# A change to a kernel

A Trainium2 kernel in Tile for eight cores. Each change is traced through the code before it is run; then its result is given, and at the end why.

## The inputs

From the reference program:

~~~python
D_MODEL = 1024
BATCH = 1
SEQ = 512
DEPTH = 1
CONV_DIM = 512
CONV_WIDTH = 3
N_HEADS = 16
N_KV_HEADS = 4
HEAD_DIM = 64
GROUP = N_HEADS // N_KV_HEADS
CMP_LEN = 32
CMP_STRIDE = 16
CMP_HIDDEN = 256
SEL_LEN = 64
SEL_TOP = 16
WINDOW = 512
Q_BLOCK = 64
N_NSA_BRANCHES = 3
D_FF = -(-8 * D_MODEL // (3 * 256)) * 256
EPS = 1e-6
Q_COLS = N_HEADS * HEAD_DIM
KV_COLS = N_KV_HEADS * HEAD_DIM
IN_SIZES = (CONV_DIM, CONV_DIM, CONV_DIM, Q_COLS,
            KV_COLS, KV_COLS, KV_COLS, KV_COLS, KV_COLS, KV_COLS,
            N_NSA_BRANCHES * N_HEADS, D_MODEL, D_MODEL)
IN_COLS = sum(IN_SIZES)
kernel_name = "hybrid_shortconv_nsa_gated_merge"
_drawn_inputs = setup_float32
def setup_float32(seed: int = 0) -> dict:
    key = jax.random.key(0)
    ks = jax.random.split(key, 20)
    L = DEPTH
    nrm = lambda k, shape, fan_in: jax.random.normal(k, shape, jnp.float32) * (fan_in ** -0.5)
    gain = lambda k, shape: 1.0 + 0.05 * jax.random.normal(k, shape, jnp.float32)
    return {
        "x": jax.random.normal(ks[0], (BATCH, SEQ, D_MODEL), jnp.float32),
        "w_in": nrm(ks[1], (L, D_MODEL, IN_COLS), D_MODEL),
        "conv_w": nrm(ks[2], (L, CONV_WIDTH, CONV_DIM), CONV_WIDTH),
        "w_conv_out": nrm(ks[3], (L, CONV_DIM, D_MODEL), CONV_DIM),
        "cmp_pos_k": 0.1 * jax.random.normal(ks[4], (L, CMP_LEN, HEAD_DIM), jnp.float32),
        "cmp_w1_k": nrm(ks[5], (L, CMP_LEN * HEAD_DIM, CMP_HIDDEN), CMP_LEN * HEAD_DIM),
        "cmp_w2_k": nrm(ks[6], (L, CMP_HIDDEN, HEAD_DIM), CMP_HIDDEN),
        "cmp_pos_v": 0.1 * jax.random.normal(ks[7], (L, CMP_LEN, HEAD_DIM), jnp.float32),
        "cmp_w1_v": nrm(ks[8], (L, CMP_LEN * HEAD_DIM, CMP_HIDDEN), CMP_LEN * HEAD_DIM),
        "cmp_w2_v": nrm(ks[9], (L, CMP_HIDDEN, HEAD_DIM), CMP_HIDDEN),
        "w_attn_out": nrm(ks[10], (L, Q_COLS, D_MODEL), Q_COLS),
        "w_o": nrm(ks[11], (L, D_MODEL, D_MODEL), D_MODEL),
        "g_mix": gain(ks[12], (L, D_MODEL)),
        "g_ffn": gain(ks[13], (L, D_MODEL)),
        "w_gate": nrm(ks[14], (L, D_MODEL, D_FF), D_MODEL),
        "w_up": nrm(ks[15], (L, D_MODEL, D_FF), D_MODEL),
        "w_down": nrm(ks[16], (L, D_FF, D_MODEL), D_FF),
        "g_final": gain(ks[17], (D_MODEL,)),
    }
def setup_float32(seed=0):
    import zlib
    import numpy as np
    out = dict(_drawn_inputs(seed))
    spreads = {}
    factors = {'cmp_pos_k': 32.685, 'cmp_pos_v': 3.527}
    for name, (base, spread) in spreads.items():
        noise = np.random.default_rng([zlib.crc32(name.encode()), seed]).standard_normal(out[name].shape)
        drawn = base * np.exp(spread * noise) if base else spread * noise
        out[name] = __import__('jax').numpy.asarray(drawn.astype(out[name].dtype))
    for name, factor in factors.items():
        out[name] = (out[name] * factor).astype(out[name].dtype)
    return out
def setup_inputs():
    return {k: jnp.asarray(v).astype(jnp.bfloat16) for k, v in setup_float32(0).items()}
~~~

## The kernel

This version passes the check below. Parts that the changes do not touch are left out, as marked.

~~~python
from concourse import mybir
import concourse.bass as bass
from concourse.libnrt import PhysicalAddress, get_dma_mask_from_physical, logical_to_physical_core_id
from concourse.masks import make_identity, make_causal_mask
ACT = mybir.ActivationFunctionType
ALU = mybir.AluOpType
AX = mybir.AxisListType
BF = mybir.dt.bfloat16
F32 = mybir.dt.float32
I32 = mybir.dt.int32
ALL8 = ("core_a", "core_b", "hbm")
G8 = [list(range(8))]
EPS = 1e-6
NEG = -1.0e30
def input_shard_spec():
    return {
        "w_gate": (None, None, ALL8),
        "w_up": (None, None, ALL8),
        "w_down": (None, ALL8, None),
    }
def kernel(tc, ins, outs):
    nc = tc.nc
# ... lines 23 to 25 left out
    PE, DVE, SC, GP, SP = nc.tensor, nc.vector, nc.scalar, nc.gpsimd, nc.sync
    pid = nc.partition_id()
    kvh = pid // 2
    with tc.sbuf_pool(name="cst", bufs=1) as C, tc.sbuf_pool(name="wk", bufs=2) as W, \
            tc.sbuf_pool(name="tiny", bufs=4) as T, \
            tc.psum_pool(name="p2", bufs=2) as P, tc.psum_pool(name="p1", bufs=1) as P1:
        def bank(tag, shape=(128, 512), dt=F32):
            return (P if tag in ("pp", "s", "st") else P1).tile(list(shape), dt, name="b_" + tag, tag=tag)
        gm = C.tile([8, 128], BF, name="gm")
        gf = C.tile([8, 128], BF, name="gf")
        pos = C.tile([32, 128], BF, name="pos")
        xtt = C.tile([128, 4, 1024], BF, name="xtt", tag="xt")
        xt = [xtt[:, t, :] for t in range(4)]
        def wload(dst, start, n):
            SP.dma_start(out=dst, in_=win[0, :, bass.ds(start, n)].rearrange("(k p) f -> p k f", p=128))
        wq = C.tile([128, 8, 128], BF, name="wq", tag="x_a")
        wkk = C.tile([128, 8, 128], BF, name="wkk", tag="x_b")
        wvg = C.tile([128, 8, 134], BF, name="wvg")
        wg48 = C.tile([128, 8, 48], BF, name="wg48")
        wcv = C.tile([128, 8, 128], BF, name="wcv", tag="x_c")
        wbhc = C.tile([128, 8, 192], BF, name="wbhc")
        wgc = C.tile([128, 8, 128], BF, name="wgc", tag="x_e")
        wga = C.tile([128, 8, 128], BF, name="wga", tag="x_f")
        w1 = [C.tile([128, 16, 256], BF, name=f"w1{n}", tag=f"w1{n}") for n in "kv"]
        w2 = [C.tile([128, 2, 64], BF, name=f"w2{n}") for n in "kv"]
        for t in range(3):
            SP.dma_start(out=xt[t], in_=x[0, 128 * t:128 * (t + 1), :])
        wload(wkk[:, :, 0:64], 3072 + kvh * 64, 64)
        wload(wkk[:, :, 64:128], 3584 + kvh * 64, 64)
        xn = C.tile([128, 512], BF, name="xn")
        rr0 = C.tile([128, 64], F32, name="rr0")
        R = C.tile([128, 8, 64], F32, name="R")
        cw = C.tile([64, 3], BF, name="cw")
        wco = C.tile([128, 4, 1024], BF, name="wco")
        xo = C.tile([128, 512], BF, name="xo")
        wao = C.tile([128, 8, 1024], BF, name="wao")
        wo = C.tile([128, 8, 1024], BF, name="wo")
        wg = C.tile([128, 8, 352], BF, name="wg")
        wu = C.tile([128, 8, 352], BF, name="wu")
        wd = C.tile([128, 3, 1024], BF, name="wd")
        gfin = C.tile([128, 256], BF, name="gfin")
        idn = C.tile([128, 128], BF, name="idn")
        warm = C.tile([128, 1], F32, name="warm")
        epst = C.tile([128, 1], F32, name="epst")
        onesf = C.tile([128, 128], F32, name="onesf")
        onesb = C.tile([128, 128], BF, name="onesb")
        one1 = C.tile([1, 1], F32, name="one1")
        cm = C.tile([128, 128], BF, name="cm")
        kaug = [C.tile([128, 512], BF, name=f"kaug{b}") for b in range(2)]
        qaug = [C.tile([128, 512], BF, name=f"qaug{h}") for h in range(2)]
        vaug = C.tile([128, 2, 4, 65], BF, name="vaug")
        mc = C.tile([128, 4, 32], F32, name="mc")
        vcb = C.tile([64, 128], BF, name="vcb")
        upad = C.tile([64, 514], BF, name="upad")
        quad = C.tile([128, 4, 32], F32, name="quad")
        pairf = C.tile([128, 64], F32, name="pairf")
        def periodic(ap, period, value):
            GP.memset(ap, 0.0)
            for o in range(0, 128, period):
                GP.affine_select(out=ap, in_=ap, compare_op=ALU.not_equal, fill=value, base=-o,
                                 pattern=[[0, n] for n in ap.shape[1:-1]] + [[-1, period]], channel_multiplier=1)
        gmT = C.tile([128, 8], F32, name="gmT")
        gfT = C.tile([128, 8], F32, name="gfT")
        posT = C.tile([128, 32], BF, name="posT")
        nT = C.tile([128, 8, 512], BF, name="nT", tag="big0")
        oT = C.tile([128, 8, 64], BF, name="oT")
        bcv = C.tile([64, 8, 64], BF, name="bcv")
        Gc = C.tile([128, 8, 64], BF, name="Gc")
        Ga = C.tile([128, 8, 64], BF, name="Ga")
        oA = C.tile([128, 8, 64], BF, name="oA")
        bA = C.tile([64, 8, 64], BF, name="bA")
        GcA = C.tile([128, 8, 64], BF, name="GcA")
        GaA = C.tile([128, 8, 64], BF, name="GaA")
        perm = lambda ap: ap.rearrange("p (t s a) -> p t s a", t=4, s=8)
        own = lambda ap: ap.rearrange("p s (t a) -> p t s a", t=4)
        def behind(tiles, ap):
            for t in tiles:
                DVE.tensor_copy(t, ap)
        with tc.manual_schedule(engines={mybir.EngineType.PE, mybir.EngineType.DVE, mybir.EngineType.Activation, mybir.EngineType.Pool, mybir.EngineType.SP}):
            with tc.collective(replica_groups=G8, shared_outs=[bA[:], GcA[:], oA[:], GaA[:], R[:]], sems=5) as cc:
                DVE.memset(epst[:], EPS)
                SC.activation(warm[:], epst[:], ACT.Sqrt)
                SC.dma_start(out=gm[:], in_=ins["g_mix"][0, :].rearrange("(k p) -> k p", p=128))
                apid = nc.scalar.partition_id()
                for hf in range(2):
                    SC.dma_start(out=xn[64 * hf:64 * hf + 64, :], in_=x[0, bass.ds(apid * 64, 64), 512 * hf:512 * hf + 512])
                SC.dma_start(out=xt[3], in_=x[0, 384:512, :])
                dumb = C.tile([128, 128], BF, name="dumb")
                DVE.memset(dumb[:], 0.0)
                DVE.memset(onesf[:], 1.0 / 1024)
                DVE.memset(onesb[:], 1.0 / 1024)
                DVE.memset(one1[:], 1.0)
                for b in range(2):
                    DVE.memset(qaug[b][64:128, :], 0.0)
# ... lines 120 to 123 left out
                dum = bank("o")
                def spin(n):
                    for _ in range(n):
                        PE.matmul(dum[:, 0:128], lhsT=dumb[:], rhs=dumb[:], start=True, stop=True)
                spin(18)
                pg = bank("m", (128, 64), BF)
                PE.transpose(pg[:, 0:8], gm[:], idn[0:8, 0:8])
                DVE.tensor_copy(gmT[:], pg[:, 0:8])
                spin(4)
                jk2 = C.tile([128, 512], BF, name="jk2")
                ssn = C.tile([128, 1], F32, name="ssn")
                dsn = C.tile([128, 64], F32, name="dsn")
                pss = bank("m", (128, 68))
                for t in range(4):
                    pt = [bank("pp", (128, 5, 128), BF), bank("s", (128, 3, 128), BF)]
                    for k in (0, 5, 1, 6, 2, 7, 3, 4):
                        PE.transpose(pt[k // 5][:, k % 5, :], xt[t][:, 128 * k:128 * k + 128], idn[:])
                    for k in range(5, 8):
                        SC.activation(nT[:, k, 128 * t:128 * t + 128], pt[1][:, k - 5, :], ACT.Copy, scale=gmT[:, k:k + 1])
                    DVE.tensor_tensor(nT[:, 0:5, 128 * t:128 * t + 128], pt[0][:], gmT[:, 0:5].unsqueeze(2).to_broadcast([128, 5, 128]), op=ALU.mult)
                    if t == 1:
                        SC.activation(jk2[:], xn[:], ACT.Square, accum_out=ssn[:])
                    elif t == 2:
                        DVE.tensor_scalar(dsn[:], pairf[:], ssn[:], None, op0=ALU.mult)
                        PE.matmul(pss[:, 0:64], lhsT=onesf[:], rhs=dsn[:], start=True, stop=True)
                        SC.activation(rr0[:], pss[:, 0:64], ACT.Sqrt, bias=epst[:])
                        DVE.reciprocal(rr0[:], rr0[:])
                        inc = cc.remote_dma_broadcast_einops(R[:], rr0[:], remote_sem=cc.sems[4], repeat="R p f -> S p R f")
                        cc.wait_inc(cc.sems[4], inc, acquire=[R[:]])
                        behind((wq[0:1, 0, 0:1],), rr0[0:1, 0:1])
                SC.activation(warm[:], epst[:], ACT.Exp)
                wload(wq[:], 1536 + pid * 128, 128)
                wload(wcv[:, :, 0:64], 2560 + kvh * 64, 64)
                wload(wcv[:, :, 64:128], 2816 + kvh * 64, 64)
                wload(wvg[:, :, 0:64], 3328 + kvh * 64, 64)
                wload(wvg[:, :, 64:128], 3840 + kvh * 64, 64)
                wload(wg48[:], 4096, 48)
                SP.dma_start(out=gf[:], in_=ins["g_ffn"][0, :].rearrange("(k p) -> k p", p=128))
                SP.dma_start(out=pos[0:16, :], in_=ins["cmp_pos_k"][0].rearrange("(j p) d -> j (p d)", p=2))
# ... lines 163 to 181 left out
                def load_wo(hf):
                    SP.dma_start(out=wo[:, 4 * hf:4 * hf + 4, :], in_=ins["w_o"][0, 512 * hf:512 * hf + 512, :].rearrange("(r p) f -> p r f", p=128))
# ... lines 184 to 192 left out
                def proj(w, m):
                    ps = bank("pp")
                    for k in range(8):
                        PE.matmul(ps[0:m, :], lhsT=w[:, k, :], rhs=nT[:, k, :], start=(k == 0), stop=(k == 7))
                    return ps
                def mul(out, a, b):
                    DVE.tensor_tensor(out, a, b, op=ALU.mult)
# ... lines 200 to 207 left out
                for t in range(4):
                    PE.matmul(prv[:, t:t + 1], lhsT=Rn[0:1, 128 * t:128 * t + 128], rhs=one1[:], start=True, stop=True)
                rv = C.tile([128, 4], F32, name="rv")
                rh = C.tile([128, 4], F32, name="rh")
                DVE.tensor_copy(rv[:], prv[:])
                DVE.tensor_scalar(rh[:], prv[:], 0.5, None, op0=ALU.mult)
                DVE.tensor_copy(wvg[:, :, 128:134].rearrange("p k (b h) -> p k b h", h=2),
                                wg48[:].rearrange("p k (b h) -> p k b h", h=16)[:, :, :, bass.ds(2 * pid, 2)])
                periodic(quad[:], 32, 1.0 / 1024)
                msum = C.tile([128, 2, 32], BF, name="msum")
                GP.memset(msum[:], 0.0)
                for t in range(2):
                    for r in range(8):
                        GP.affine_select(out=msum[:, t, 16 * t:16 * t + 16], in_=msum[:, t, 16 * t:16 * t + 16], compare_op=ALU.not_equal, fill=1.0,
                                         base=-16 * r, pattern=[[-1, 16]], channel_multiplier=1)
                R2 = C.tile([64, 512], F32, name="R2")
                GP.tensor_tensor(R2[:], Rn[0:64, :], Rn[0:64, :], op=ALU.mult)
                blk = [C.tile([128, 16, 32], BF, name=f"blk{n}") for n in "kv"]
                gat = C.tile([128, 4, 6], F32, name="gat")
                negm = [C.tile([128, 4, 2], BF, name=f"negm{h}") for h in range(2)]
                osum = C.tile([128, 4, 128], F32, name="osum")
                osb = C.tile([128, 4, 128], BF, name="osb")
                obc = C.tile([128, 4, 2, 64], F32, name="obc")
                kcm = C.tile([64, 32], BF, name="kcm")
                ge = C.tile([128, 4, 32], BF, name="ge")
                z = C.tile([128, 4, 32], F32, name="z")
                pce = C.tile([128, 4, 2, 32], BF, name="pce")
                ic = C.tile([128, 4, 2], F32, name="ic")
                def stage_cv():
                    ps = bank("pp")
                    for k in range(8):
                        PE.matmul(ps[:], lhsT=wcv[:, k, :], rhs=nT[:, k, :], start=(k == 0), stop=(k == 7))
                        yield
                    cvt = C.tile([128, 512], BF, name="cvt")
                    mul(cvt[:], ps[:], Rn)
                    for i in range(2):
                        src = cvt[64 * i:64 * i + 64, :]
                        for p in range(2):
                            for jj in range(2):
                                ap = src[:, 16 * jj:16 * jj + 496].rearrange("d (n j p) -> d j n p", j=8, p=2)[:, :, :, p]
                                (SC.copy if jj and i == 0 else GP.tensor_copy)(blk[i][64 * p:64 * p + 64, 8 * jj:8 * jj + 8, 0:31], ap)
                def stage_v():
                    for t2 in range(2):
                        pv = bank("mo"[t2], (128, 2, 134))
                        for t in range(2):
                            for k in range(8):
                                tt = 2 * t2 + t
                                PE.matmul(pv[:, t, :], lhsT=nT[:, k, 128 * tt:128 * tt + 128], rhs=wvg[:, k, :], start=(k == 0), stop=(k == 7))
                                if k % 4 == 3:
                                    yield
                        for t in range(2):
                            tt = 2 * t2 + t
                            SC.activation(vaug[:, :, tt, 0:64], pv[:, t, 0:128].rearrange("p (b d) -> p b d", b=2), ACT.Copy, scale=rv[:, tt:tt + 1])
                            SC.activation(gat[:, tt, :], pv[:, t, 128:134], ACT.Tanh, scale=rh[:, tt:tt + 1])
                    DVE.tensor_scalar(gat[:], gat[:], 0.5, 0.5, op0=ALU.mult, op1=ALU.add)
                cwf = C.tile([64, 3], F32, name="cwf")
                dcw = C.tile([64, 3, 64], BF, name="dcw")
                bA2 = C.tile([128, 4, 64], BF, name="bA2")
                hs = C.tile([128, 512], BF, name="hs")
                bs = C.tile([64, 512], BF, name="bs")
                u0 = C.tile([64, 512], F32, name="u0")
                def stage_h():
                    ph = bank("pp")
                    for k in range(8):
                        PE.matmul(ph[:], lhsT=wbhc[:, k, 0:128], rhs=nT[:, k, :], start=(k == 0), stop=(k == 7))
                        yield
                    SC.copy(hs[64:128, :], ph[64:128, :])
                    mul(bs[:], ph[0:64, :], Rn[0:64, :])
                    GP.tensor_copy(cwf[:], cw[:])
                    for k in range(3):
                        GP.tensor_scalar(dcw[:, k, :], idn[0:64, 0:64], cwf[:, k:k + 1], None, op0=ALU.mult)
                def stage_conv():
                    pc = bank("pp")
                    for k in range(8):
                        PE.matmul(pc[:], lhsT=wbhc[:, k, 64:192], rhs=nT[:, k, :], start=(k == 0), stop=(k == 7))
                        yield
                    mul(u0[:], pc[64:128, :], hs[64:128, :])
                    GP.tensor_tensor(upad[:, 2:514], u0[:], R2[:], op=ALU.mult)
                def stage_taps():
                    pcv = bank("pp")
                    for k in range(3):
                        PE.matmul(pcv[0:64, :], lhsT=dcw[:, k, :], rhs=upad[:, k:k + 512], start=(k == 0), stop=(k == 2))
                    yield
                    mul(own(bcv[:]), perm(pcv[0:64, :]), perm(bs[:]))
                    swap(0, bA, bcv)
                def stage_yconv():
                    b2 = bA[:].rearrange("p (j o) f -> p j o f", o=2)
                    for o in range(2):
                        DVE.tensor_copy(bA2[64 * o:64 * o + 64], b2[:, :, o])
                    for c in range(8):
                        for r in range(4):
                            PE.matmul(yc[:, c, :], lhsT=wco[:, r, 128 * c:128 * c + 128], rhs=bA2[:, r, :], start=(r == 0), stop=(r == 3))
                        if c % 2:
                            yield
                xoT = C.tile([128, 2, 4, 64], BF, name="xoT")
                def stage_xo():
                    pxo = bank("pp", (128, 4, 2, 64), BF)
                    for c in range(4):
                        PE.transpose(pxo[:, c].rearrange("p h i -> p (h i)"), xo[:, 128 * c:128 * c + 128], idn[:])
                    SC.copy(xoT[:].rearrange("p h c i -> p c h i"), pxo[:])
                    yield
                def stage_gate(w, dst, i, far):
                    ps = bank("pp")
                    for k in range(8):
                        PE.matmul(ps[:], lhsT=w[:, k, :], rhs=nT[:, k, :], start=(k == 0), stop=(k == 7))
                        yield
                    tg = W.tile([128, 512], F32, name="tg")
                    mul(tg[:], ps[:], Rn)
                    yield
                    SC.activation(tg[:], tg[:], ACT.Tanh, scale=0.5)
                    yield
                    DVE.tensor_scalar(own(dst[:]), perm(tg[:]), 0.5, 0.5, op0=ALU.mult, op1=ALU.add)
                    swap(i, far, dst)
                def stage_pos():
                    pg2 = bank("m", (128, 64), BF)
                    PE.transpose(pg2[:, 0:8], gf[:], idn[0:8, 0:8])
                    PE.transpose(pg2[:, 32:64], pos[:], idn[0:32, 0:32])
                    DVE.tensor_copy(gfT[:], pg2[:, 0:8])
                    DVE.tensor_copy(posT[:], pg2[:, 32:64])
                    for i in range(2):
                        GP.tensor_copy(blk[i][:, :, 31:32], posT[:, 16 * i:16 * i + 16].unsqueeze(2))
                    yield
                def stage_hid(i):
                    pc = bank("mo"[i], (128, 2, 32))
                    for hc in range(2):
                        for j in range(16):
                            PE.matmul(pc[:, hc, :], lhsT=w1[i][:, j, 128 * hc:128 * hc + 128], rhs=blk[i][:, j, :], start=(j == 0), stop=(j == 15))
                            if j % 8 == 7:
                                yield
                    pcb = T.tile([128, 2], F32, name="pcb")
                    DVE.tensor_copy(pcb[:], pc[:, :, 31])
                    DVE.tensor_tensor(z[:, 2 * i:2 * i + 2, :], pc[:], pcb[:].unsqueeze(2).to_broadcast([128, 2, 32]), op=ALU.add)
                def stage_gelu():
                    z2 = C.tile([128, 4, 32], F32, name="z2")
                    mul(z2[:], z[:], z[:])
                    DVE.tensor_scalar(z2[:], z2[:], 0.044715, 1.0, op0=ALU.mult, op1=ALU.add)
                    mul(z2[:], z2[:], z[:])
                    yield
                    yield
                    yield
                    th = C.tile([128, 4, 32], F32, name="th")
                    SC.activation(th[:], z2[:], ACT.Tanh, scale=0.7978845608028654)
                    yield
                    DVE.scalar_tensor_tensor(ge[:], in0=th[:], scalar=1.0, in1=z[:], op0=ALU.add, op1=ALU.mult)
                    ge2 = C.tile([128, 2, 2, 32], BF, name="ge2")
                    for d in range(2):
                        GP.tensor_copy(ge2[:, :, d, :], ge[:, 2:4, :])
                    yield
                    yield
                    pk = bank("m", (64, 128))
                    for hc in range(2):
                        PE.matmul(pk[:, 0:32], lhsT=w2[0][:, hc, :], rhs=ge[:, hc, :], start=(hc == 0), stop=(hc == 1))
                    for hc in range(2):
                        PE.matmul(pk[:, 64:128], lhsT=ge2[:, hc, :, :].rearrange("p a b -> p (a b)"), rhs=w2[1][:, hc, :], start=(hc == 0), stop=(hc == 1))
                    SC.activation(kcm[:], pk[:, 0:32], ACT.Copy, scale=0.5)
                    SC.activation(vcb[0:32, 0:64], pk[0:32, 64:128], ACT.Copy, scale=0.5)
                    SC.activation(vcb[32:64, 64:128], pk[32:64, 64:128], ACT.Copy, scale=0.5)
                    yield
                    yield
                def stage_cscore():
                    sc = bank("o", (128, 4, 2, 32))
                    for t in range(4):
                        for h in range(2):
                            PE.matmul(sc[:, t, h, :], lhsT=qaug[h][0:64, 128 * t:128 * t + 128], rhs=kcm[:], start=True, stop=True)
                    yield
                    sm = C.tile([128, 4, 2, 32], F32, name="sm")
                    DVE.tensor_tensor(sm[:], sc[:], mc[:].unsqueeze(2).to_broadcast([128, 4, 2, 32]), op=ALU.add)
                    mx = C.tile([128, 4, 2], F32, name="mxc")
                    DVE.tensor_reduce(mx[:], sm[:], axis=AX.X, op=ALU.max)
                    DVE.tensor_scalar(mx[:], mx[:], -1.0e20, None, op0=ALU.max)
                    DVE.tensor_tensor(sm[:], sm[:], mx[:].unsqueeze(3).to_broadcast([128, 4, 2, 32]), op=ALU.subtract)
                    yield
                    yield
                    yield
                    SC.activation(pce[:], sm[:], ACT.Exp, scale=0.125)
                    yield
                    pct = bank("m", (64, 512), BF)
                    for t in range(4):
                        PE.transpose(pct[:, 128 * t:128 * t + 128], pce[:, t].rearrange("p h n -> p (h n)"), idn[:])
                    dc = C.tile([128, 4, 2], F32, name="dc")
                    DVE.tensor_reduce(dc[:], pce[:], axis=AX.X, op=ALU.add)
                    DVE.tensor_scalar(ic[:], dc[:], 1e-30, None, op0=ALU.max)
                    DVE.reciprocal(ic[:], ic[:])
                    mul(ic[:], ic[:], gat[:, :, 0:2])
                    yield
                    pcs = C.tile([64, 512], BF, name="pcs")
                    SC.copy(pcs[:], pct[:])
                    yield
                    yield
                    oc = bank("o", (128, 4, 2, 64))
                    for t in range(4):
                        PE.matmul(oc[:, t].rearrange("p h d -> p (h d)"), lhsT=pcs[:, 128 * t:128 * t + 128], rhs=vcb[:], start=True, stop=True)
                    yield
                    mul(obc[:], oc[:], ic[:].unsqueeze(3).to_broadcast([128, 4, 2, 64]))
                    yield
                def both(a, b):
                    live = [iter(a), iter(b)]
                    while live:
                        for g in list(live):
                            try:
                                next(g)
                            except StopIteration:
                                live.remove(g)
                                continue
                            yield
                def chain(*gs):
                    for g in gs:
                        yield from g
                def splice(g, n, h):
                    g = iter(g)
                    for _ in range(n):
                        next(g)
                        yield
                    yield from h
                    yield from g
                def row_max(h, nf, hook=None):
                    mt = T.tile([128, 4, 2], F32, name="mt")
                    for t in range(4):
                        n = 128 * (t + 1)
                        nb = 2 if t < 2 else 1
                        for b0 in range(0, 2, nb):
                            s = bank("s", (128, nb, 512 // nb))
                            for bi in range(nb):
                                PE.matmul(s[:, bi, 0:n], lhsT=qaug[h][:, n - 128:n], rhs=kaug[b0 + bi][:, 0:n], start=True, stop=False)
                                PE.matmul(s[:, bi, n - 128:n], lhsT=idn[:], rhs=cm[:], start=False, stop=True)
                            DVE.tensor_reduce(mt[:, t, b0:b0 + nb], s[:, :, 0:n], axis=AX.X, op=ALU.max)
                            fill(nf)
                        if t == 1 and hook:
                            hook()
                    DVE.tensor_scalar(negm[h][:], mt[:], -1.0, None, op0=ALU.mult)
                def put_max(h):
                    nm = bank("s", (66, 512), BF)
                    for t in range(4):
                        PE.transpose(nm[64:66, 128 * t:128 * t + 128], negm[h][:, t, :], idn[:])
                    SC.copy(qaug[h][64:66, :], nm[64:66, :])
                def scores(h, b, fills):
                    pts = []
                    for j in range(4):
                        st = bank("st")
                        n = 512 - 128 * j
                        PE.matmul(st[:, 0:n], lhsT=kaug[b][:, 128 * j:128 * j + 128], rhs=qaug[h][:, 128 * j:512], start=True, stop=True)
                        pt = W.tile([128, 512], BF, name=f"pt{j}")
                        SC.activation(pt[:, 0:n], st[:, 0:n], ACT.Exp, scale=0.125)
                        GP.affine_select(out=pt[:, 0:128], in_=pt[:, 0:128], compare_op=ALU.is_ge, fill=0.0, base=0, pattern=[[1, 128]], channel_multiplier=-1)
                        pts.append(pt)
                        fill(fills[j])
                    return pts
                def weigh(h, b, pts):
                    o = bank("s", (128, 4, 65))
                    for t in range(4):
                        for j in range(t + 1):
                            PE.matmul(o[:, t, :], lhsT=pts[j][:, 128 * (t - j):128 * (t - j) + 128], rhs=vaug[:, b, j, :], start=(j == 0), stop=(j == t))
                    ir = T.tile([128, 4], F32, name="ir")
                    DVE.tensor_scalar(ir[:], o[:, :, 64], 1e-30, None, op0=ALU.max)
                    DVE.reciprocal(ir[:], ir[:])
                    mul(ir[:], ir[:], gat[:, :, 2 * (b + 1) + h])
                    irb = ir[:].unsqueeze(2).to_broadcast([128, 4, 64])
                    hsl = slice(64 * h, 64 * h + 64)
                    if b == 0:
                        mul(osum[:, :, hsl], o[:, :, 0:64], irb)
                    else:
                        ob = W.tile([128, 4, 64], F32, name="ob")
                        mul(ob[:], o[:, :, 0:64], irb)
                        (DVE if h else GP).tensor_tensor((osb if h else osum)[:, :, hsl], osum[:, :, hsl], ob[:], op=ALU.add)
                def swap(i, d, s):
                    inc = cc.remote_dma_broadcast_einops(d[:], s[:], remote_sem=cc.sems[i], rearrange="R p S f -> S p R f")
                    cc.wait_inc(cc.sems[i], inc, acquire=[d[:]])
                work = chain(stage_cv(), stage_v(), stage_pos(),
                             both(chain(stage_h(), stage_conv(), splice(stage_gate(wgc, Gc, 1, GcA), 5, stage_taps()), stage_xo(), stage_gate(wga, Ga, 3, GaA)),
                                  chain(stage_hid(0), stage_hid(1), stage_gelu(), stage_cscore())))
                def fill(n):
                    for _ in range(n):
                        next(work, None)
                fill(8)
                row_max(0, 1)
                row_max(1, 2, lambda: put_max(0))
                p00 = scores(0, 0, (3, 4, 3, 3))
                put_max(1)
                p01 = scores(0, 1, (3, 4, 3, 3))
                weigh(0, 0, p00)
                p10 = scores(1, 0, (3, 4, 3, 3))
                weigh(0, 1, p01)
                p11 = scores(1, 1, (3, 4, 3, 3))
                weigh(1, 0, p10)
                GP.tensor_tensor(osum[:, :, 64:128], osum[:, :, 64:128], obc[:, :, 1, :], op=ALU.add)
                GP.tensor_tensor(osb[:, :, 0:64], osum[:, :, 0:64], obc[:, :, 0, :], op=ALU.add)
                weigh(1, 1, p11)
                yc = bank("pp", (128, 8, 64))
                m1 = C.tile([128, 8, 64], F32, name="m1", tag="x_a")
                fill(100)
                work = stage_yconv()
                fill(2)
                pot = bank("m", (128, 512), BF)
                for t in range(4):
                    PE.transpose(pot[:, 128 * t:128 * t + 128], osb[:, t, :], idn[:])
                DVE.tensor_copy(own(oT[:]), perm(pot[:]))
                swap(2, oA, oT)
                behind((wo[0:1, 4, 0:1], wg[0:1, 0, 0:1]), oT[0:1, 0, 0:1])
                load_wo(1)
                SP.dma_start(out=wg[:], in_=ins["w_gate"][0].rearrange("(k p) f -> p k f", p=128))
                fill(100)
                mul(m1[:], yc[:], GcA[:])
                SC.activation(warm[:], epst[:], ACT.Sqrt)
                dum = bank("o")
                spin(24)
            cols = ((0, 2), (2, 4), (4, 8))
            phT = [bank(tag, (128, b - a, 64)) for tag, (a, b) in zip(("m", "o", "st"), cols)]
            for p, (a, b) in zip(phT, cols):
                PE.matmul(p[:].rearrange("p c i -> p (c i)"), lhsT=idn[:], rhs=xoT[:].rearrange("p h c i -> p (h c) i")[:, a:b, :].rearrange("p c i -> p (c i)"), start=True, stop=False)
            mix = C.tile([128, 8, 64], BF, name="mix")
            m2 = C.tile([128, 8, 64], F32, name="m2", tag="x_b")
            for ch in range(4):
                ya = bank("s", (128, 2, 64))
                cs = slice(2 * ch, 2 * ch + 2)
                for c in range(2):
                    for r in range(8):
                        col = 128 * (2 * ch + c)
                        PE.matmul(ya[:, c, :], lhsT=wao[:, r, col:col + 128], rhs=oA[:, r, :], start=(r == 0), stop=(r == 7))
                mul(m2[:, cs, :], ya[:], GaA[:, cs, :])
                DVE.tensor_tensor(mix[:, cs, :], m1[:, cs, :], m2[:, cs, :], op=ALU.add)
            def out_proj(i, k0, k1):
                a, b = cols[i]
                for c in range(a, b):
                    for k in range(k0, k1):
                        PE.matmul(phT[i][:, c - a, :], lhsT=wo[:, k, 128 * c:128 * c + 128], rhs=mix[:, k, :], start=False, stop=(k == 7 and c == b - 1))
            for i, k0, k1 in ((0, 0, 6), (1, 0, 4), (0, 6, 8), (1, 4, 8), (2, 0, 8)):
                out_proj(i, k0, k1)
            gh = [C.tile([128, b - a, 64], BF, name=f"gh{i}") for i, (a, b) in enumerate(cols)]
            N2 = [C.tile([128, b - a, 8, 64], BF, name=f"N2{i}", tag=("w1k", "w1v", "N2c")[i]) for i, (a, b) in enumerate(cols)]
            rr = C.tile([128, 64], F32, name="rr")
            RR = C.tile([128, 8, 64], F32, name="RR", tag="x_c")
            rtok = C.tile([128, 4], F32, name="rtok")
            hT = [C.tile([128, 8, 64], BF, name=f"hT{i}") for i in range(2)]
            sqT = C.tile([128, 8, 64], BF, name="sqT")
            for i, (a, b) in enumerate(cols):
                mul(gh[i][:], phT[i][:], gfT[:, a:b].unsqueeze(2).to_broadcast([128, b - a, 64]))
                SC.activation(sqT[:, a:b], phT[i][:], ACT.Square)
            for i, (a, b) in enumerate(cols):
                SC.copy(hT[0][:, a:b], phT[i][:])
# ... lines 547 to 553 left out
            act = C.tile([128, 3, 512], BF, name="act")
            Dtt = C.tile([128, 4, 1024], BF, name="Dtt", tag="xt")
            RS = C.tile([128, 4, 1024], BF, name="RS")
            FA = C.tile([128, 4, 1024], BF, name="FA", tag="big0")
            FO = [C.tile([128, 256], BF, name=f"FO{i}") for i in range(3)]
# ... lines 559 to 561 left out
            def gate_up(i, j, g):
                w = wu if g else wg
                a, b = cols[i]
                if i == 0:
                    gps[j, g] = bank(gtag[3 * g + j])
                for k in range(a, b):
                    PE.matmul(gps[j, g][0:ms[j], :], lhsT=w[:, k, 128 * j:128 * j + ms[j]],
                              rhs=N2[i][:, k - a].rearrange("p r i -> p (r i)"), start=(k == 0), stop=(k == 7))
            with tc.collective(replica_groups=G8, shared_outs=[n[:] for n in N2] + [RR[:]], sems=4) as cc:
                for i in range(3):
                    i0 = cc.remote_dma_broadcast_einops(N2[i][:], gh[i][:], remote_sem=cc.sems[i], repeat="R p c f -> S p c R f")
                    cc.wait_inc(cc.sems[i], i0, acquire=[N2[i][:]])
                pss = bank("pp", (128, 64))
                for c in range(8):
                    PE.matmul(pss[:], lhsT=onesb[:], rhs=sqT[:, c, :], start=(c == 0), stop=(c == 7))
                SC.activation(rr[:], pss[:], ACT.Sqrt, bias=epst[:])
                DVE.reciprocal(rr[:], rr[:])
                SC.activation(warm[:], rr[:, 0:1], ACT.Silu)
                i2 = cc.remote_dma_broadcast_einops(RR[:], rr[:], remote_sem=cc.sems[3], repeat="R p f -> S p R f")
                cc.wait_inc(cc.sems[3], i2, acquire=[RR[:]])
                for i in range(2):
                    for j in range(3):
                        gate_up(i, j, 0)
            rrow = C.tile([1, 4, 8, 16], F32, name="rrow")
            GP.tensor_copy(rrow[:].rearrange("o t r a -> o r t a"), RR[0:1].rearrange("o r (t a) -> o r t a", t=4))
            GP.memset(FA[:], 0.0)
            pr = lambda ap: ap.rearrange("p (s t a) -> p s t a", s=8, t=4)
            sgs = []
            for j in range(3):
                m = ms[j]
                gate_up(2, j, 0)
                sg = C.tile([128, 512], F32, name=f"sg{j}")
                mul(sg[0:m, :], gps[j, 0][0:m, :], RR[0:m].rearrange("p r i -> p (r i)"))
                SC.activation(sg[0:m, :], sg[0:m, :], ACT.Silu)
                sgs.append(sg)
            for j in range(3):
                m = ms[j]
                for i in range(3):
                    gate_up(i, j, 1)
                if j == 1:
                    prt = bank("pp", (128, 4))
                    for t in range(4):
                        PE.matmul(prt[:, t:t + 1], lhsT=rrow[:, t].rearrange("o r a -> o (r a)"), rhs=one1[:], start=True, stop=True)
                    DVE.tensor_copy(rtok[:], prt[:])
                mul(act[0:m, j, :].rearrange("p (t s a) -> p s t a", t=4, s=8), pr(sgs[j][0:m, :]), pr(gps[j, 1][0:m, :]))
            SC.activation(warm[:], epst[:], ACT.Sqrt)
            pieces = ((0, 2), (2, 3), (3, 4))
            psf = [None] * 3
            def residual(p):
                psf[p] = bank(("pp", "pp", "s")[p], (128, 256))
                i0 = (0, 32, 32)[p]
                for half in range(2):
# ... lines 614 to 623 left out
            def keep(t):
                dst = Dtt[:, t].rearrange("p (h f) -> p h f", h=2)
                DVE.tensor_scalar(dst[:, 0], pd[t, 0][:], rtok[:, t:t + 1], None, op0=ALU.mult)
                SC.activation(dst[:, 1], pd[t, 1][:], ACT.Copy, scale=rtok[:, t:t + 1])
            orr = out[0].rearrange("(t q) f -> q t f", q=128)
            def total(p):
# ... lines 630 to 633 left out
                ssf = T.tile([128, 1], F32, name="ssf")
                SC.activation(jk2[:, 0:256], psf[p][:], ACT.Square, accum_out=ssf[:])
                return ssf
            def norm(p, ssf):
                psr = bank("st", (128, 1))
                PE.matmul(psr[:], lhsT=quad[:].rearrange("p c i -> p (c i)"), rhs=ssf[:], start=True, stop=True)
                rf = T.tile([128, 1], F32, name="rf")
# ... lines 641 to 644 left out
            with tc.collective(replica_groups=G8, shared_outs=[RS[:], FA[:]], sems=6) as cc:
                def spread(p):
                    a, b = pieces[p]
                    i0 = cc.remote_dma_broadcast_einops(RS[:, a:b], Dtt[:, a:b], remote_sem=cc.sems[p], rearrange="R (S a) t f -> S (R a) t f")
                    cc.wait_inc(cc.sems[p], i0, acquire=[RS[:, a:b]])
                def gather(p):
                    a, b = pieces[p]
                    for arm in tc.SwitchCoreId([mybir.EngineType.Pool]):
# ... lines 653 to 660 left out
                        if me == 0:
                            cc.wait_inc(cc.sems[3 + p], sum(bin(m).count("1") for m in masks), acquire=[FA[:, a:b]])
                residual(0)
                residual(1)
# ... lines 665 to 690 left out
~~~

## The check

Each version is built for the chip and then run in the instruction-level simulator with its race detector on. The run must end, and the outputs must be finite and agree with the reference within bounds. A version can fail by a data race, a semaphore race, a deadlock, NaN or inf, wrong values, a read of memory that it has not written, or a refusal by the build. The simulator fills memory that was never written with NaN and refuses most reads of bytes that still belong to an earlier tile. Tile gives a tile its slot at its first write; tiles of one tag take their slots in the order in which the code first writes them, while other ready work may be reordered; a deadlock over slots is found when the kernel is built.

## Change 1, to the kernel above

~~~diff
--- before.py
+++ after.py
@@ -50,8 +50,6 @@
         w2 = [C.tile([128, 2, 64], BF, name=f"w2{n}") for n in "kv"]
         for t in range(3):
             SP.dma_start(out=xt[t], in_=x[0, 128 * t:128 * (t + 1), :])
-        wload(wkk[:, :, 0:64], 3072 + kvh * 64, 64)
-        wload(wkk[:, :, 64:128], 3584 + kvh * 64, 64)
         xn = C.tile([128, 512], BF, name="xn")
         rr0 = C.tile([128, 64], F32, name="rr0")
         R = C.tile([128, 8, 64], F32, name="R")
@@ -106,10 +104,13 @@
                 DVE.memset(epst[:], EPS)
                 SC.activation(warm[:], epst[:], ACT.Sqrt)
                 SC.dma_start(out=gm[:], in_=ins["g_mix"][0, :].rearrange("(k p) -> k p", p=128))
+                SC.dma_start(out=xt[3], in_=x[0, 384:512, :])
                 apid = nc.scalar.partition_id()
                 for hf in range(2):
                     SC.dma_start(out=xn[64 * hf:64 * hf + 64, :], in_=x[0, bass.ds(apid * 64, 64), 512 * hf:512 * hf + 512])
-                SC.dma_start(out=xt[3], in_=x[0, 384:512, :])
+                wload(wkk[:, :, 0:64], 3072 + kvh * 64, 64)
+                wload(wkk[:, :, 64:128], 3584 + kvh * 64, 64)
+                wload(wq[:], 1536 + pid * 128, 128)
                 dumb = C.tile([128, 128], BF, name="dumb")
                 DVE.memset(dumb[:], 0.0)
                 DVE.memset(onesf[:], 1.0 / 1024)
@@ -129,7 +130,6 @@
                 pg = bank("m", (128, 64), BF)
                 PE.transpose(pg[:, 0:8], gm[:], idn[0:8, 0:8])
                 DVE.tensor_copy(gmT[:], pg[:, 0:8])
-                spin(4)
                 jk2 = C.tile([128, 512], BF, name="jk2")
                 ssn = C.tile([128, 1], F32, name="ssn")
                 dsn = C.tile([128, 64], F32, name="dsn")
@@ -138,21 +138,22 @@
                     pt = [bank("pp", (128, 5, 128), BF), bank("s", (128, 3, 128), BF)]
                     for k in (0, 5, 1, 6, 2, 7, 3, 4):
                         PE.transpose(pt[k // 5][:, k % 5, :], xt[t][:, 128 * k:128 * k + 128], idn[:])
+                    if t == 2:
+                        SC.activation(jk2[:], xn[:], ACT.Square, accum_out=ssn[:])
+                        GP.tensor_scalar(dsn[:], pairf[:], ssn[:], None, op0=ALU.mult)
                     for k in range(5, 8):
                         SC.activation(nT[:, k, 128 * t:128 * t + 128], pt[1][:, k - 5, :], ACT.Copy, scale=gmT[:, k:k + 1])
                     DVE.tensor_tensor(nT[:, 0:5, 128 * t:128 * t + 128], pt[0][:], gmT[:, 0:5].unsqueeze(2).to_broadcast([128, 5, 128]), op=ALU.mult)
-                    if t == 1:
-                        SC.activation(jk2[:], xn[:], ACT.Square, accum_out=ssn[:])
-                    elif t == 2:
-                        DVE.tensor_scalar(dsn[:], pairf[:], ssn[:], None, op0=ALU.mult)
+                    if t:
+                        spin((0, 4, 8, 8)[t])
+                    if t == 3:
                         PE.matmul(pss[:, 0:64], lhsT=onesf[:], rhs=dsn[:], start=True, stop=True)
                         SC.activation(rr0[:], pss[:, 0:64], ACT.Sqrt, bias=epst[:])
                         DVE.reciprocal(rr0[:], rr0[:])
                         inc = cc.remote_dma_broadcast_einops(R[:], rr0[:], remote_sem=cc.sems[4], repeat="R p f -> S p R f")
                         cc.wait_inc(cc.sems[4], inc, acquire=[R[:]])
-                        behind((wq[0:1, 0, 0:1],), rr0[0:1, 0:1])
+                        behind((wcv[0:1, 0, 0:1],), rr0[0:1, 0:1])
                 SC.activation(warm[:], epst[:], ACT.Exp)
-                wload(wq[:], 1536 + pid * 128, 128)
                 wload(wcv[:, :, 0:64], 2560 + kvh * 64, 64)
                 wload(wcv[:, :, 64:128], 2816 + kvh * 64, 64)
                 wload(wvg[:, :, 0:64], 3328 + kvh * 64, 64)
@@ -214,6 +215,9 @@
                 DVE.tensor_copy(wvg[:, :, 128:134].rearrange("p k (b h) -> p k b h", h=2),
                                 wg48[:].rearrange("p k (b h) -> p k b h", h=16)[:, :, :, bass.ds(2 * pid, 2)])
                 periodic(quad[:], 32, 1.0 / 1024)
+                same = C.tile([16, 4, 16], F32, name="same")
+                GP.memset(same[:], 0.0)
+                GP.affine_select(out=same[:], in_=same[:], compare_op=ALU.not_equal, fill=1.0, base=0, pattern=[[0, 4], [-1, 16]], channel_multiplier=1)
                 msum = C.tile([128, 2, 32], BF, name="msum")
                 GP.memset(msum[:], 0.0)
                 for t in range(2):
@@ -291,9 +295,6 @@
                     mul(own(bcv[:]), perm(pcv[0:64, :]), perm(bs[:]))
                     swap(0, bA, bcv)
                 def stage_yconv():
-                    b2 = bA[:].rearrange("p (j o) f -> p j o f", o=2)
-                    for o in range(2):
-                        DVE.tensor_copy(bA2[64 * o:64 * o + 64], b2[:, :, o])
                     for c in range(8):
                         for r in range(4):
                             PE.matmul(yc[:, c, :], lhsT=wco[:, r, 128 * c:128 * c + 128], rhs=bA2[:, r, :], start=(r == 0), stop=(r == 3))
@@ -342,9 +343,8 @@
                     mul(z2[:], z[:], z[:])
                     DVE.tensor_scalar(z2[:], z2[:], 0.044715, 1.0, op0=ALU.mult, op1=ALU.add)
                     mul(z2[:], z2[:], z[:])
-                    yield
-                    yield
-                    yield
+                    for _ in range(5):
+                        yield
                     th = C.tile([128, 4, 32], F32, name="th")
                     SC.activation(th[:], z2[:], ACT.Tanh, scale=0.7978845608028654)
                     yield
@@ -352,8 +352,8 @@
                     ge2 = C.tile([128, 2, 2, 32], BF, name="ge2")
                     for d in range(2):
                         GP.tensor_copy(ge2[:, :, d, :], ge[:, 2:4, :])
-                    yield
-                    yield
+                    for _ in range(4):
+                        yield
                     pk = bank("m", (64, 128))
                     for hc in range(2):
                         PE.matmul(pk[:, 0:32], lhsT=w2[0][:, hc, :], rhs=ge[:, hc, :], start=(hc == 0), stop=(hc == 1))
@@ -380,6 +380,7 @@
                     yield
                     yield
                     SC.activation(pce[:], sm[:], ACT.Exp, scale=0.125)
+                    yield
                     yield
                     pct = bank("m", (64, 512), BF)
                     for t in range(4):
@@ -440,7 +441,7 @@
                     for t in range(4):
                         PE.transpose(nm[64:66, 128 * t:128 * t + 128], negm[h][:, t, :], idn[:])
                     SC.copy(qaug[h][64:66, :], nm[64:66, :])
-                def scores(h, b, fills):
+                def scores(h, b, fills, hook=None):
                     pts = []
                     for j in range(4):
                         st = bank("st")
@@ -451,6 +452,8 @@
                         GP.affine_select(out=pt[:, 0:128], in_=pt[:, 0:128], compare_op=ALU.is_ge, fill=0.0, base=0, pattern=[[1, 128]], channel_multiplier=-1)
                         pts.append(pt)
                         fill(fills[j])
+                        if j == 1 and hook:
+                            hook()
                     return pts
                 def weigh(h, b, pts):
                     o = bank("s", (128, 4, 65))
@@ -472,40 +475,46 @@
                 def swap(i, d, s):
                     inc = cc.remote_dma_broadcast_einops(d[:], s[:], remote_sem=cc.sems[i], rearrange="R p S f -> S p R f")
                     cc.wait_inc(cc.sems[i], inc, acquire=[d[:]])
+                ga = stage_gate(wga, Ga, 3, GaA)
                 work = chain(stage_cv(), stage_v(), stage_pos(),
-                             both(chain(stage_h(), stage_conv(), splice(stage_gate(wgc, Gc, 1, GcA), 5, stage_taps()), stage_xo(), stage_gate(wga, Ga, 3, GaA)),
-                                  chain(stage_hid(0), stage_hid(1), stage_gelu(), stage_cscore())))
+                             both(chain(stage_h(), stage_conv(), splice(stage_gate(wgc, Gc, 1, GcA), 5, stage_taps()), stage_xo()),
+                                  chain(stage_hid(0), stage_hid(1), stage_gelu(), stage_cscore())),
+                             (next(ga) for _ in range(8)))
                 def fill(n):
                     for _ in range(n):
                         next(work, None)
+                def partial():
+                    weigh(1, 0, p10)
+                    GP.tensor_tensor(osum[:, :, 64:128], osum[:, :, 64:128], obc[:, :, 1, :], op=ALU.add)
+                    GP.tensor_tensor(osb[:, :, 0:64], osum[:, :, 0:64], obc[:, :, 0, :], op=ALU.add)
                 fill(8)
                 row_max(0, 1)
                 row_max(1, 2, lambda: put_max(0))
                 p00 = scores(0, 0, (3, 4, 3, 3))
                 put_max(1)
-                p01 = scores(0, 1, (3, 4, 3, 3))
-                weigh(0, 0, p00)
-                p10 = scores(1, 0, (3, 4, 3, 3))
-                weigh(0, 1, p01)
-                p11 = scores(1, 1, (3, 4, 3, 3))
-                weigh(1, 0, p10)
-                GP.tensor_tensor(osum[:, :, 64:128], osum[:, :, 64:128], obc[:, :, 1, :], op=ALU.add)
-                GP.tensor_tensor(osb[:, :, 0:64], osum[:, :, 0:64], obc[:, :, 0, :], op=ALU.add)
+                p01 = scores(0, 1, (3, 4, 3, 3), lambda: weigh(0, 0, p00))
+                p10 = scores(1, 0, (3, 4, 3, 3), lambda: weigh(0, 1, p01))
+                p11 = scores(1, 1, (3, 4, 3, 3), partial)
+                fill(100)
+                bA_pairs = bA[:].rearrange("p (j o) f -> p j o f", o=2)
+                for o in range(2):
+                    DVE.tensor_copy(bA2[64 * o:64 * o + 64], bA_pairs[:, :, o])
                 weigh(1, 1, p11)
                 yc = bank("pp", (128, 8, 64))
                 m1 = C.tile([128, 8, 64], F32, name="m1", tag="x_a")
+                work = stage_yconv()
                 fill(100)
-                work = stage_yconv()
-                fill(2)
+                next(ga)
                 pot = bank("m", (128, 512), BF)
                 for t in range(4):
                     PE.transpose(pot[:, 128 * t:128 * t + 128], osb[:, t, :], idn[:])
                 DVE.tensor_copy(own(oT[:]), perm(pot[:]))
                 swap(2, oA, oT)
+                for _ in ga:
+                    pass
                 behind((wo[0:1, 4, 0:1], wg[0:1, 0, 0:1]), oT[0:1, 0, 0:1])
                 load_wo(1)
                 SP.dma_start(out=wg[:], in_=ins["w_gate"][0].rearrange("(k p) f -> p k f", p=128))
-                fill(100)
                 mul(m1[:], yc[:], GcA[:])
                 SC.activation(warm[:], epst[:], ACT.Sqrt)
                 dum = bank("o")
@@ -530,13 +539,15 @@
                 for c in range(a, b):
                     for k in range(k0, k1):
                         PE.matmul(phT[i][:, c - a, :], lhsT=wo[:, k, 128 * c:128 * c + 128], rhs=mix[:, k, :], start=False, stop=(k == 7 and c == b - 1))
-            for i, k0, k1 in ((0, 0, 6), (1, 0, 4), (0, 6, 8), (1, 4, 8), (2, 0, 8)):
+            for i, k0, k1 in ((0, 0, 4), (1, 0, 4), (2, 0, 2), (0, 4, 8), (1, 4, 8), (2, 2, 8)):
                 out_proj(i, k0, k1)
             gh = [C.tile([128, b - a, 64], BF, name=f"gh{i}") for i, (a, b) in enumerate(cols)]
             N2 = [C.tile([128, b - a, 8, 64], BF, name=f"N2{i}", tag=("w1k", "w1v", "N2c")[i]) for i, (a, b) in enumerate(cols)]
             rr = C.tile([128, 64], F32, name="rr")
             RR = C.tile([128, 8, 64], F32, name="RR", tag="x_c")
             rtok = C.tile([128, 4], F32, name="rtok")
+            r16 = C.tile([16, 4], F32, name="r16")
+            rsel = C.tile([16, 4, 16], F32, name="rsel")
             hT = [C.tile([128, 8, 64], BF, name=f"hT{i}") for i in range(2)]
             sqT = C.tile([128, 8, 64], BF, name="sqT")
             for i, (a, b) in enumerate(cols):
@@ -567,7 +578,7 @@
                 for k in range(a, b):
                     PE.matmul(gps[j, g][0:ms[j], :], lhsT=w[:, k, 128 * j:128 * j + ms[j]],
                               rhs=N2[i][:, k - a].rearrange("p r i -> p (r i)"), start=(k == 0), stop=(k == 7))
-            with tc.collective(replica_groups=G8, shared_outs=[n[:] for n in N2] + [RR[:]], sems=4) as cc:
+            with tc.collective(replica_groups=G8, shared_outs=[n[:] for n in N2] + [RR[:], rtok[:]], sems=5) as cc:
                 for i in range(3):
                     i0 = cc.remote_dma_broadcast_einops(N2[i][:], gh[i][:], remote_sem=cc.sems[i], repeat="R p c f -> S p c R f")
                     cc.wait_inc(cc.sems[i], i0, acquire=[N2[i][:]])
@@ -577,13 +588,15 @@
                 SC.activation(rr[:], pss[:], ACT.Sqrt, bias=epst[:])
                 DVE.reciprocal(rr[:], rr[:])
                 SC.activation(warm[:], rr[:, 0:1], ACT.Silu)
+                DVE.tensor_tensor(rsel[:], rr[0:16].rearrange("p (t a) -> p t a", t=4), same[:], op=ALU.mult)
+                DVE.tensor_reduce(r16[:], rsel[:], axis=AX.X, op=ALU.add)
                 i2 = cc.remote_dma_broadcast_einops(RR[:], rr[:], remote_sem=cc.sems[3], repeat="R p f -> S p R f")
                 cc.wait_inc(cc.sems[3], i2, acquire=[RR[:]])
+                i3 = cc.remote_dma_broadcast_einops(rtok[:], r16[:], remote_sem=cc.sems[4], repeat="R a t -> S (R a) t")
+                cc.wait_inc(cc.sems[4], i3, acquire=[rtok[:]])
                 for i in range(2):
                     for j in range(3):
                         gate_up(i, j, 0)
-            rrow = C.tile([1, 4, 8, 16], F32, name="rrow")
-            GP.tensor_copy(rrow[:].rearrange("o t r a -> o r t a"), RR[0:1].rearrange("o r (t a) -> o r t a", t=4))
             GP.memset(FA[:], 0.0)
             pr = lambda ap: ap.rearrange("p (s t a) -> p s t a", s=8, t=4)
             sgs = []
@@ -598,11 +611,6 @@
                 m = ms[j]
                 for i in range(3):
                     gate_up(i, j, 1)
-                if j == 1:
-                    prt = bank("pp", (128, 4))
-                    for t in range(4):
-                        PE.matmul(prt[:, t:t + 1], lhsT=rrow[:, t].rearrange("o r a -> o (r a)"), rhs=one1[:], start=True, stop=True)
-                    DVE.tensor_copy(rtok[:], prt[:])
                 mul(act[0:m, j, :].rearrange("p (t s a) -> p s t a", t=4, s=8), pr(sgs[j][0:m, :]), pr(gps[j, 1][0:m, :]))
             SC.activation(warm[:], epst[:], ACT.Sqrt)
             pieces = ((0, 2), (2, 3), (3, 4))
~~~

### Trace

1. The diff, in order.
- The two `wkk` loads move from before `manual_schedule` to inside it. The `xt[3]` load goes ahead of `xn` on the scalar queue, and the `wq` load goes ahead of the norm.
- `spin(4)` goes, and `spin((0, 4, 8, 8)[t])` comes into the `t` loop (bank `o`).
- The `ssn`/`dsn` work moves to t == 2 with `dsn` on GP. The `pss` matmul and the `R` broadcast move to t == 3, and `behind` marks `wcv` in place of `wq`.
- New tile `same` [16, 4, 16].
- The `bA2` copies move out of `stage_yconv`.
- `stage_gelu` gains two and then two yields; `stage_cscore` gains one after the `Exp`.
- `scores` gains a `hook` after j == 1. `weigh(0, 0)`, `weigh(0, 1)` and `partial` run from hooks.
- `ga` leaves `both` and runs as eight steps at the end of `work`; its tail is drawn by hand around `pot`.
- `out_proj` is reordered. `rtok` now arrives by a broadcast of `r16` on `cc.sems[4]`, with `sems=5`; `rrow` and `prt` go.

2. Loads. Are `wkk` and `wq` still written before their readers? Both `wload` calls stand ahead of the transposes in program order, and any projection needs `nT`, which is written later. `wq` no longer waits for `rr0`. `behind((wcv[0:1, 0, 0:1],), ...)` writes one element that `wload(wcv[:, :, 0:64], ...)` then overwrites, an ordinary write-after-write that Tile orders. Closed.

3. `GP.tensor_scalar(dsn[:], pairf[:], ssn[:], ...)`: the operands are F32 in SBUF, with a [128, 1] scalar. The Trainium skill's GPSIMD page bars PSUM, and no operand here is in PSUM. `ssn` is written one line earlier by the `accum_out`. `dsn` is read at t == 3 by `pss`, after its write. Legal and ordered.

4. Banks in the prologue. `pg` and `pss` share tag `m` with one buffer. `pg` is last read by the `gmT` copy, and `pss` is first written at t == 3, so the slot is free. `dum` holds `o` until the last `spin(8)`. The printed next user of `o` is `stage_v` with t2 = 1, later on PE. No cycle is seen here. Lines 200 to 207 are left out and not guessed at.

5. `same`: the pattern gives p - a, `not_equal` keeps 0 where p differs from a, and 1.0 is filled where p == a. So `r16[p, t]` is `rr[p, 16t + p]`. The broadcast places it at partition 16R + a. The removed matmul took `rrow[:, t]` as (r a), so it put the same value at the same partition. Values agree. Index 4 fits `sems=5`.

6. `ga`. `stage_gate` yields 8 times in the k loop, then after `mul` and after `Tanh`: 10. Eight draws by the generator expression never reach its end, so no StopIteration escapes. Its `pp` bank stays unread until `next(ga)`; `yc` takes the other `pp` buffer, last `pxo`'s, which `xoT` has read. `next(ga)` does the `mul`, and the closing loop does the tanh, the scaling and `swap(3, ...)`. Closed.

7. `pt` slots. W has two buffers per tag. `p00` and `p01` fill them; `p10`'s `pt0` needs `p00`'s, which `weigh(0, 0, p00)` has read during `scores(0, 1)`. `p11` needs `p01`'s, read by `weigh(0, 1, p01)` during `scores(1, 0)`. `partial` reads `p10`, already assigned by then. Closed.

8. Does `partial` meet everything it reads? Its lines are `weigh(1, 0, p10)`, then `GP.tensor_tensor(osum[:, :, 64:128], ..., obc[:, :, 1, :], op=ALU.add)` and `osb[:, :, 0:64]` from `obc[:, :, 0, :]`. `obc` has one writer: `mul(obc[:], oc[:], ic...)` near the end of `stage_cscore`, which advances only by `fill`. So the draws have to be counted.

9. Draws made before `partial`:
- `fill(8)`: 8.
- `row_max` has trips 1 + 1 + 2 + 2 = 6 (nb is 2 for t < 2, else 1). `row_max(0, 1)` draws 6 and `row_max(1, 2)` draws 12. Running total 26.
- `scores(0, 0)`, `scores(0, 1)`, `scores(1, 0)` draw 3 + 4 + 3 + 3 = 13 each: 39. Running total 65.
- `scores(1, 1)` at j = 0 and j = 1 draws 3 + 4 = 7; the hook follows that fill. Total 72.
`weigh` and `put_max` draw none.

10. Draws needed for `obc`:
- `stage_cv` 8; `stage_v` 2 × 2 × 2 = 8; `stage_pos` 1. Sum 17.
- Left arm of `both`: `stage_h` 8, `stage_conv` 8, spliced gate 10 plus taps 1, `stage_xo` 1. Sum 28.
- Right arm: `stage_hid` 4 + 4; `stage_gelu` 5 + 1 + 4 + 2 = 12; `stage_cscore` 1 + 3 + 2 + 1 + 2 + 1 + 1 = 11. Sum 31, and `obc` is written in the step that ends at the 31st.
`both` alternates, so draws 18 and 19 are left 1 and right 1, and draw 73 is right 28; the left arm has ended after 28. Right 31 falls on draw 17 + 28 + 31 = 76.

11. Cross-check on the earlier code: the right arm had 4 + 4 + 8 + 10 = 26 steps and the left 38, so `obc` came at 17 + 26 + 26 = 69. The reads came after all four `scores` calls, 78 draws in. That order held by nine. Now the write is at 76 and the read after 72.

12. Where the generator stands at draw 72: 55 draws into `both`, 28 left and 27 right. Right 27 is step 7 of `stage_cscore`, just past `mul(ic[:], ic[:], gat[:, :, 0:2])`. Still to come are `SC.copy(pcs[:], pct[:])` (draw 73), the `oc` matmuls (75) and `mul(obc...)` (76). The fills at j = 2 and the rest of `scores(1, 1)` supply them only after `partial` has been emitted.

13. Can anything else write `obc` or order it? It is created once, `obc = C.tile([128, 4, 2, 64], F32, name="obc")`, under its own tag, and no memset touches it. Tile derives dependencies from program order, so the GP read is taken as preceding the `mul`; the later write would even be made to wait for the read. No schedule repairs this: both GP adds read a tile with no earlier write, on every core.

14. The rest, briefly. `bA2` is copied after `fill(100)`, by which point `swap(0, bA, bcv)` has been emitted, so `bA` has its writer. The `out_proj` order keeps k == 7 of each group in the last slice. `yc` is allocated before `work = stage_yconv()` is drawn. `down`, `gather`, `norm`, `residual` and `total` are partly left out, and the verdict does not rest on them.

15. Weighing: the one fault found is certain, independent of schedule, and comes from a count of 72 against 76. The forecast is a read of never-written memory in `obc`. If it were let through, the simulator's NaN fill would carry into `osum` and `osb`, but the unwritten read is met first.

Verdict before the run: it reads memory that it has not written, or goes out of bounds (chance of passing: 4 in 100).

### Result

The version read memory that it had not written, or went out of bounds.

~~~text
concourse.bass_interp.WorkerFailure: Worker process crashed during simulation: 1 (exit code 1), 2 (exit code 1), 3 (exit code 1), 4 (exit code 1), 5 (exit code 1), 6 (exit code 1), 7 (exit code 1), 8 (exit code 1)
Worker 1 raised RuntimeError: Attempt to read data for sbuf tensor obc_479 (id: 79) accessed memory that's uninitialized
(The other workers' errors are in this exception's `raised`, and on stderr.)
~~~

## Trying a fix

Steps 8 to 13 found this fault: worker 1's uninitialized `obc_479` is the tile `obc` that `partial` reads. Both adds must follow the draw that writes `obc`; after `fill(100)` they do whatever the yield counts, and `weigh(1, 0, p10)` keeps its hook.

~~~diff
--- before.py
+++ after.py
@@ -486,6 +486,4 @@
                 def partial():
                     weigh(1, 0, p10)
-                    GP.tensor_tensor(osum[:, :, 64:128], osum[:, :, 64:128], obc[:, :, 1, :], op=ALU.add)
-                    GP.tensor_tensor(osb[:, :, 0:64], osum[:, :, 0:64], obc[:, :, 0, :], op=ALU.add)
                 fill(8)
                 row_max(0, 1)
@@ -497,4 +495,6 @@
                 p11 = scores(1, 1, (3, 4, 3, 3), partial)
                 fill(100)
+                GP.tensor_tensor(osum[:, :, 64:128], osum[:, :, 64:128], obc[:, :, 1, :], op=ALU.add)
+                GP.tensor_tensor(osb[:, :, 0:64], osum[:, :, 0:64], obc[:, :, 0, :], op=ALU.add)
                 bA_pairs = bA[:].rearrange("p (j o) f -> p j o f", o=2)
                 for o in range(2):
~~~

`work` holds 17 + 28 + 31 + 8 = 84 draws, so `fill(100)` after 78 exhausts it and `obc` is written. The adds still precede `weigh(1, 1, p11)`, which reads `osum[:, :, 64:128]`, and the transposes of `osb`. The patch adds no tile. The remaining risk is a fault that the first one hid, chiefly the new `rtok` broadcast, the held `pp` bank of `ga` or the left-out lines. Chance of passing: 82 in 100.

The patched version passed the check.

The run confirms that both adds now follow the write of `obc`; the patched version was not run on a chip. This cures the fault, since `osum` and `osb` receive the intended sum. It gives up only the adds' place in the hook, while `weigh(1, 0, p10)` stays there. By the same count, calling `partial` after all four trips of `scores(1, 1)`, 78 draws in, would also put the adds behind the write at draw 76 (not run).

## Why change 1 failed

The deciding rule, from the code and the message, is that the write of a tile must be emitted before its read. A generator's writes take their place in program order only when they are drawn. Before the change these lines were protected by place alone: the adds stood after all four `scores` calls, nine draws past the write. A chip would be harmed too (not run), because the code makes the adds take whatever bytes lie in `obc`.

The trace in hindsight. The forecast was right. Steps 8 to 13 decided it, and the counts in steps 9 to 12 hold on recounting.

The failing run settles the read of `obc`. The patched version keeps the other places examined, such as the `rtok` broadcast, the hand-drawn `ga`, the pt slots and the `bA2` copies, and it passes, so none of these fails the check.

Step 4 rests partly on left-out lines for bank `o`, as it says. Step 2 rests on left-out readers of `wkk` and `wq` and does not say so.

To carry over. When a change adds yields to a generator that `fill` draws, or moves a reader of its result into an earlier hook, count the draws made before the reader against the draw that performs the write.
